# A change to a kernel

A Trainium2 kernel in Tile. Each change is traced through the code before it is run; then its result is given, and at the end why.

## The inputs

From the reference program:

~~~python
D_MODEL = 1024
BATCH = 1
SEQ = 512
DEPTH = 1
GRID_W = 64
CTX_LEN = 256
N_DIR = 2
GDN_HEADS = 8
GDN_DK = 128
GDN_DV = 128
GDN_CHUNK = 64
CONV_K = 3
HGRN_HEADS = 8
HGRN_DK = 128
HGRN_DV = 128
HGRN_CHUNK = 64
D_FF = 4 * D_MODEL
EPS = 1e-6
QKV_W = GDN_HEADS * (2 * GDN_DK + GDN_DV)
IN_WIDTHS = (
    QKV_W,
    GDN_HEADS * GDN_DV,
    N_DIR * GDN_HEADS,
    N_DIR * GDN_HEADS,
    N_DIR * HGRN_HEADS * HGRN_DK,
    HGRN_HEADS * HGRN_DK,
    HGRN_HEADS * HGRN_DV,
    HGRN_HEADS * HGRN_DV,
    2 * D_MODEL,
)
IN_TOTAL = sum(IN_WIDTHS)
kernel_name = "hybrid_gdn_hgrn2_dit_block"
_drawn_inputs = setup_inputs
def setup_inputs(seed: int = 0) -> dict:
    key = jax.random.key(seed)
    ks = jax.random.split(key, 20)
    f32 = jnp.float32
    def nrm(k, shape, scale):
        return scale * jax.random.normal(k, shape, f32)
    dt = jnp.exp(jax.random.uniform(ks[10], (DEPTH, N_DIR, GDN_HEADS), f32,
                                    float(np.log(1e-3)), float(np.log(1e-1))))
    return {
        "x": nrm(ks[0], (BATCH, SEQ, D_MODEL), 1.0),
        "c": nrm(ks[1], (BATCH, D_MODEL), 1.0),
        "ctx": nrm(ks[2], (BATCH, CTX_LEN, D_MODEL), 1.0),
        "c_ctx": nrm(ks[3], (D_MODEL,), 1.0),
        "w_ada": nrm(ks[4], (DEPTH, D_MODEL, 6 * D_MODEL), 0.5 * D_MODEL ** -0.5),
        "b_ada": nrm(ks[5], (DEPTH, 6 * D_MODEL), 0.02),
        "norm_g": 1.0 + nrm(ks[6], (DEPTH, 4, D_MODEL), 0.02),
        "w_in": nrm(ks[7], (DEPTH, D_MODEL, IN_TOTAL), D_MODEL ** -0.5),
        "conv_w": nrm(ks[8], (DEPTH, CONV_K, CONV_K, QKV_W), 1.0 / CONV_K),
        "gdn_a_log": jnp.log(jax.random.uniform(ks[9], (DEPTH, N_DIR, GDN_HEADS), f32, 1.0, 16.0)),
        "gdn_dt_bias": dt + jnp.log(-jnp.expm1(-dt)),
        "gdn_norm_w": 1.0 + nrm(ks[11], (DEPTH, GDN_DV), 0.02),
        "hgrn_lb_logits": nrm(ks[12], (DEPTH + 1, N_DIR, HGRN_HEADS * HGRN_DK), 0.5),
        "hgrn_norm_w": 1.0 + nrm(ks[13], (DEPTH, HGRN_DV), 0.02),
        "w_branch_a": nrm(ks[14], (DEPTH, GDN_HEADS * GDN_DV, D_MODEL), (GDN_HEADS * GDN_DV) ** -0.5),
        "w_branch_b": nrm(ks[15], (DEPTH, HGRN_HEADS * HGRN_DV, D_MODEL), (HGRN_HEADS * HGRN_DV) ** -0.5),
        "w_out": nrm(ks[16], (DEPTH, D_MODEL, D_MODEL), D_MODEL ** -0.5),
        "w_mlp_in": nrm(ks[17], (DEPTH, D_MODEL, D_FF), D_MODEL ** -0.5),
        "w_mlp_out": nrm(ks[18], (DEPTH, D_FF, D_MODEL), D_FF ** -0.5),
    }
def setup_inputs(seed=0):
    import zlib
    import numpy as np
    out = dict(_drawn_inputs(seed))
    spreads = {}
    factors = {'ctx': 3.489,
     'c_ctx': 5.464,
     'norm_g': 4.098,
     'gdn_norm_w': 8.0,
     'hgrn_lb_logits': 6.091,
     'hgrn_norm_w': 8.0}
    for name, (base, spread) in spreads.items():
        noise = np.random.default_rng([zlib.crc32(name.encode()), seed]).standard_normal(out[name].shape)
        drawn = base * np.exp(spread * noise) if base else spread * noise
        out[name] = jnp.asarray(drawn.astype(out[name].dtype))
    for name, factor in factors.items():
        out[name] = (out[name] * factor).astype(out[name].dtype)
    return out
~~~

## The kernel

This version passes the check below. Parts that the changes do not touch are left out, as marked.

~~~python
from contextlib import ExitStack
from heapq import heappop, heappush
from itertools import cycle
import numpy as np
import concourse.bacc as bacc
import concourse.bass as bass
import concourse.tile as tile
from concourse import mybir
from concourse.bass_utils import run_bass_kernel_spmd
F32 = mybir.dt.float32
F32R = mybir.dt.float32r
BF16 = mybir.dt.bfloat16
# ... lines 13 to 16 left out
PSUM = bass.MemoryType.PSUM
DRAM = bass.MemoryType.DRAM
P = 128
NK = 8
TL, TC = 512, 256
T = TL + TC
NB, NBL = 6, 4
NH = 8
EPS = 1e-6
LEVELS = (1, 2, 4, 8, 16, 32, 64)
OQ, OK_, OV, OGA, OA, OF, OQB, OI, OGB, OMG = 0, 1024, 2048, 3072, 4096, 4128, 6176, 7200, 8224, 9248
ORDER_DENSE = [('k', 0), ('f0', 0), ('qb', 0), ('gb', 0), ('k', 2), ('k', 1), ('k', 4), ('k', 3), ('k', 5), ('f1', 1), ('f0', 1), ('ib', 0), ('ib', 1), ('f1', 0), ('k', 6), ('k', 7), ('q', 0), ('qb', 1), ('v', 0), ('gb', 2), ('gb', 1), ('ga', 0), ('q', 1), ('f1', 2), ('f0', 2), ('v', 1), ('qb', 2), ('ga', 1), ('f0', 3), ('f1', 3), ('qb', 3), ('v', 2), ('q', 2), ('ib', 2), ('ib', 3), ('ga', 2), ('gb', 3), ('f0', 4), ('qb', 4), ('q', 3), ('f1', 5), ('ib', 4), ('ib', 5), ('f0', 5), ('v', 3), ('gb', 4), ('f1', 4), ('ga', 3), ('qb', 5), ('q', 4), ('gb', 5), ('f0', 6), ('v', 4), ('f1', 6), ('ga', 4), ('qb', 6), ('ib', 6), ('ib', 7), ('q', 5), ('gb', 6), ('f0', 7), ('f1', 7), ('v', 5), ('qb', 7), ('ga', 5), ('q', 7), ('gb', 7), ('q', 6), ('v', 6), ('ga', 6), ('v', 7), ('mg', 0), ('ga', 7), ('mg', 1), ('mg', 2), ('mg', 4), ('mg', 3), ('mg', 6), ('mg', 12), ('mg', 7), ('mg', 5), ('mg', 8), ('mg', 10), ('mg', 13), ('mg', 11), ('mg', 9), ('mg', 15), ('mg', 14)]
ADA_FROM, ADA_STEP = 40, 1.9
WHOLE = [[4, 5, 6, 7], [0, 1, 2, 3, 4], [], []]
LAG, GAP, LAST = [0, 0, 1, 1], [0, 0, 0, 0], 0
# ... lines 32 to 37 stand in the diff
TOP = 1200
NRAW = 2
NSPLIT = 4
def uses():
    ada = [("ada", s, j) for s in range(12) for j in range(4)]
    names, late = ada[:16], ada[16:]
    for i, n in enumerate(ORDER_DENSE + [(w, c) for w in ("wb", "wa") for c in range(NK)]):
        names.append(n)
        if late and i >= ADA_FROM + ADA_STEP * (32 - len(late)):
            names.append(late.pop(0))
    names += [("wo", k) for k in range(NK)]
    names += [("m1", c) for c in range(NSPLIT)] * 2 + [("m1", c) for c in range(NSPLIT, 16)]
    names += [("m2", 0, ch, p) for ch in range(2) for p in range(8)]
    names += [("m1", c) for c in range(16, 32)]
    names += [("m2", 1, ch, p) for ch in range(2) for p in range(8)]
    return names
def ada_tiles(s):
    return [2 * s, 2 * s + 1, 8 + 2 * s, 9 + 2 * s] if s < 4 else list(range(4 * s, 4 * s + 4))
PIECES = {n: i for i, n in enumerate(dict.fromkeys(uses()))}
def colpiece(w, c0):
    return w[:, c0 : c0 + P].reshape(NK, P, P).transpose(1, 0, 2).reshape(P, NK * P)
def pack_weights(d):
    w_in, ada = d["w_in"][0], d["w_ada"][0]
    out = np.empty((len(PIECES), P, NK * P), np.float32)
    offs = {"k": OK_, "q": OQ, "v": OV, "ga": OGA, "f0": OF, "f1": OF + 1024, "qb": OQB, "ib": OI, "gb": OGB, "mg": OMG}
# ... lines 63 to 93 left out
def pack_consts():
# ... lines 95 to 118 left out
    for l, w in enumerate(LEVELS):
# ... lines 120 to 122 left out
    s = np.zeros((64, 34), np.float32)
    s[:32, :32] = np.eye(32)
    s[32:, :32] = np.eye(32)
    s[0, 32] = s[2, 32] = s[1, 33] = s[3, 33] = 1.0
    return s
# ... lines 128 to 138 stand in the diff
    @staticmethod
# ... lines 140 to 145 stand in the diff
        for c in x.shape[1:]:
            n *= c
        return n
    @staticmethod
    def packets(x):
        n, run = 1, 1
        dims = list(x.ap)
        for s, c in dims:
            n *= c
        for s, c in reversed(dims if bass.MemoryType.DRAM in str(x.space) else dims[1:]):
# ... lines 156 to 159 left out
    def cost(self, e, op, o, ins, kw, start):
        n = max([self.free(x) for x in [o] + ins[:1]])
        ps = any(bass.MemoryType.PSUM in str(x.space) for x in [o] + ins)
        if e == "pe":
            if op == "transpose":
                return 0.11
# ... lines 166 to 183 stand in the diff
            return op != "memset"
        if any(bass.MemoryType.PSUM in str(x.space) for x in [o] + ins):
            return False
        return op in ("tensor_copy", "tensor_scalar", "tensor_tensor", "scalar_tensor_tensor")
    def note(self, e, op, a, kw):
        aps = [x for x in list(a) + list(kw.values()) if hasattr(x, "tensor") and hasattr(x, "ap")]
        o, ins = aps[0], aps[1:]
        t = [x for x in a if x in TABLES]
# ... lines 192 to 198 stand in the diff
            self.t["dma"] = max(start + 1.0, self.t["dma"]) + (r * 9 + by * 0.037) / 14000
            fin = self.t["dma"] + 1.4
        else:
            c = self.cost(e, op, o, ins, kw, start)
            if e == "pe":
# ... lines 204 to 206 left out
                    c *= 1.8
            fin = start + c
            if e in self.lock and self.shared(e, op, o, ins):
                q = self.lock["pool" if e == "dve" else "dve"]
                if q > start:
# ... lines 212 to 221 stand in the diff
        self.real, self.name, self.clock, self.engine = real, name, clock, real.engine
    def __getattr__(self, op):
        f = getattr(self.real, op)
        def call(*a, **kw):
            r = f(*a, **kw)
            if self.clock.on:
                self.clock.note(self.name, op, a, kw)
            return r
        return call
def block(ctx: ExitStack, tc, xT, ctxT, x, wp, wab, vec, consts, small, alog, dtb, out, dbg=None):
    nc = tc.nc
    clk = Clock()
    pe, act, dve, pool, sp = (Engine(e, n, clk) for e, n in ((nc.tensor, "pe"), (nc.scalar, "act"), (nc.vector, "dve"), (nc.gpsimd, "pool"), (nc.sync, "sp")))
    dbg = dbg or {}
    cp = ctx.enter_context(tc.tile_pool(name="cp", bufs=1))
    wpool = ctx.enter_context(tc.tile_pool(name="wpool", bufs=2))
    ps = ctx.enter_context(tc.tile_pool(name="ps", bufs=1, space=PSUM))
# ... lines 239 to 246 stand in the diff
    def lb(name):
        return bank(next(lbs), 1, name)
    def gb(name):
        return bank("g", 1, name)
    def dump(name, t):
# ... lines 252 to 254 left out
    with tc.high_priority(offset=3 * TOP):
# ... lines 256 to 261 left out
    ones = cp.tile([P, P], F32, name="ones")
    dve.memset(ones, 1.0)
    colw = cp.tile([P, 1], F32, name="colw")
    dve.memset(colw, 1.0 / P)
    colr = cp.tile([P, 1], F32R, name="colr")
    act.copy(colr, colw)
    epst = cp.tile([P, 1], F32, name="epst")
    dve.memset(epst, EPS)
    hp = ctx.enter_context(tc.tile_pool(name="hp", bufs=1, side="right", reuse_waits="tile"))
# ... lines 271 to 279 left out
    wh = hctx.enter_context(tc.tile_pool(name="wh", bufs=1, side="right", reuse_waits="tile"))
    wk = wctx.enter_context(tc.tile_pool(name="wk", bufs=1, reuse_waits="tile"))
    def stage(name, shape=(P, T)):
        return wk.tile(list(shape), F32, tag="st", bufs=2, name=name)
    xs = []
    with tc.high_priority(offset=3 * TOP):
# ... lines 286 to 304 left out
    def cut(eng=dve):
        if loaded and (p2s or loaded[0][0] not in RES):
            n, raw = loaded.pop(0)
            if n in RES:
                hi, lo = (p2s[0].tile([P, NK * P], F32R, tag=f"u{2 * n[1] + i - 4}", bufs=1, name="wres") for i in range(2))
            elif n in ORDER_DENSE[2:4]:
                hi, lo = (q.tile([P, NK * P], F32R, tag=t, bufs=2 if t == "qBF" else 1, name=t) for q, t in (((wk, "pA"), (wk, "alo")) if n == ORDER_DENSE[2] else ((wh, "qBF"), (wh, "hk"))))
            else:
                hi = wpool.tile([P, NK * P], F32R, tag="whi", bufs=2, name="whi")
                lo = wpool.tile([P, NK * P], F32R, tag="wlo", bufs=2, name="wlo")
# ... lines 315 to 319 left out
    def weights(n, ahead=True):
# ... lines 321 to 325 left out
        m, hi, lo = ready.pop(0)
# ... lines 327 to 330 left out
    def split(x, hi, lo, eng=None):
        act.copy(hi, x)
        (eng or dve).tensor_tensor(lo, x, hi.bitcast(F32), ALU.subtract)
    def mm3g(out, wh, wl, xh, xl, c0, c1, start=True, stop=True, nk=NK):
# ... lines 335 to 346 left out
    with tc.high_priority(offset=3 * TOP):
# ... lines 348 to 364 left out
    sq2 = wh.tile([P, 2, T], F32, tag="hk", bufs=1, name="sq")
# ... lines 366 to 385 left out
    def scale(k):
        (dve if k in XDVE else pool).tensor_tensor(xs[k], xs[k], rstd, ALU.mult)
    def modulate(s):
        row = lb("adarow")
        for k in range(NK):
# ... lines 391 to 394 left out
            else:
                hi = wk.tile([P, 512], F32R, tag=(t := next(his)), bufs=2 if t[0] == "X" else 1, name="ahi")
                act.copy(hi, raw)
                p, t = next(los)
                lo = p.tile([P, 512], F32R, tag=t, bufs=2 if t == "hA" else 1, name="alo")
                dve.tensor_tensor(lo, raw, hi.bitcast(F32), ALU.subtract)
                pe.matmul(row[:4, :], cst[:, k, :], hi, start=k == 0, stop=False)
                pe.matmul(row[:4, :], cst[:, k, :], lo, start=False, stop=k == NK - 1)
            yield
        with tc.high_priority(offset=TOP):
            rs = stage("rs")[:4, :512]
            act.copy(rs, row[:4, :])
        yield
        with tc.high_priority(offset=TOP):
            ada_end(s, rs, row)
            k2 = slice(2 * s, 2 * s + 2)
            dve.tensor_scalar(gsc[:, k2, :], mod[:, 8 + 2 * s : 10 + 2 * s, :], 1.0, None, ALU.add)
            dve.tensor_tensor(gsc[:, k2, :], gsc[:, k2, :], percol(vt[:, V_NORM + 2 * s : V_NORM + 2 * s + 2], 2), ALU.mult)
        for k in range(2 * s, 2 * s + 2):
            full = wk.tile([P, T], F32, tag=f"d{k % 2}", bufs=1, name="full")
            with tc.high_priority(offset=HPRI):
                for j, c0, c1 in ((0, 0, TL), (1, TL, T)):
                    act.activation(hh[k][:, c0:c1], xs[k][:, c0:c1], AF.Identity, bias=mod[:, k, j : j + 1], scale=gsc[:, k, j : j + 1])
                    (dve if k in FDVE else pool).tensor_scalar(full[:, c0:c1], xs[k][:, c0:c1], gsc[:, k, j : j + 1], mod[:, k, j : j + 1], ALU.mult, ALU.add)
                dve.tensor_tensor(hl[k], full, hh[k].bitcast(F32), ALU.subtract)
    finished, blocked, heap, seq = {}, [], [], [0]
    def push(at, prio, gen):
        seq[0] += 1
        heappush(heap, (at, prio, seq[0], gen))
# ... lines 424 to 441 stand in the diff
        a = max(clk.t["dve"], clk.now, clk.lock["pool"]) + 0.17 + n / 960
        b = max(clk.t["pool"], clk.now, clk.lock["dve"]) + 0.12 + n * 0.00225
        return dve if ps or a < b + FAVOUR * (0.12 + n * 0.00225) else pool
    N96 = [P, NB, 16]
    ab = cp.tile([P, 32], F32, name="ab")
# ... lines 447 to 449 left out
    def strengths():
# ... lines 451 to 459 left out
        act.copy(wabs[:, :, 0:32], wab3)
        act.activation(ab[:, 0:16], ab[:, 0:16], AF.Exp)
        dve.tensor_tensor(wabs[:, :, 32:64], wab3, wabs.bitcast(F32)[:, :, 0:32], ALU.subtract)
# ... lines 463 to 522 left out
        act.copy(rows_[:, 0, :], pgr[:96, :P])
# ... lines 524 to 533 left out
    def load_grow(t, h, d, nb, e):
        sp.dma_start(t[:, :nb, :].rearrange("p n c -> p (n c)"), AP(grow.tensor, grow.offset + (e * 16 + d * 8 + h) * NB * P, [[0, P], [1, nb * P]]))
    NZ = 2
    zp = [wk.tile([P, 10, 66], F32, tag=f"zp{i}", bufs=1, name=f"zp{i}") for i in range(NZ)]
    zc = [wk.tile([P, 258], F32, name=f"zc{i}") for i in range(NZ)]
# ... lines 539 to 547 stand in the diff
            act.copy(zc[i][:, 1:257], b[:, :TC])
    def conv_stream():
        for c in range(24):
            yield [("copied", c)] + ([("ctail", c - 2)] if c > 1 else [])
            t, both, ti, dst, dst_t = convs[c]
            i = c % NZ
            w = vt[:, V_CONV + ti * 9 : V_CONV + ti * 9 + 9]
            acc = wk.tile([P, T], F32, tag="acc", bufs=2, name="acc")
            a3 = acc[:, :TL].rearrange("p (r c) -> p r c", r=8)
            for t in range(9):
                src = zp[i][:, t // 3 : t // 3 + 8, t % 3 : t % 3 + 64]
                if t == 0:
                    act.activation(a3, src, AF.Copy, scale=w[:, 0:1])
                    if both:
                        act.activation(acc[:, TL:], zc[i][:, 0:256], AF.Copy, scale=w[:, 3:4])
                    yield there(acc)
                    continue
                dve.scalar_tensor_tensor(a3, src, w[:, t : t + 1], a3, ALU.mult, ALU.add)
                yield "dve"
            if both:
                for t in range(1, 3):
                    src = zc[i][:, t : t + 256]
                    dve.scalar_tensor_tensor(acc[:, TL:], src, w[:, 3 + t : 4 + t], acc[:, TL:], ALU.mult, ALU.add)
                    yield "dve"
            tails.append(acc)
            finish(("taps", c))
    def conv_tails():
        for c in range(24):
            yield [("taps", c)]
            name, both, ti, dst, dst_t = convs[c]
            acc = tails[c]
            n = T if both else TL
            sg = wk.tile([P, T], F32, tag="sg", bufs=1, name="sg")
            act.activation(sg[:, :n], acc[:, :n], AF.Sigmoid)
            yield
            either(n).tensor_tensor(acc[:, :n], acc[:, :n], sg[:, :n], ALU.mult)
            yield
            if dst is not None:
                sp.dma_start(dst, acc[:, :n])
            if dst_t is not None:
                tr = wk.tile([P, T], F32, tag="sg", bufs=1, name="tr")
                dve.transpose(tr, acc)
                yield there(tr)
                to_rows(tr, dst_t)
            finish(("ctail", c))
            finish(name)
# ... lines 594 to 605 left out
    ms_d = dr.tile([16, TL], F32, name="ms_d")
# ... lines 607 to 656 left out
    def solve(bt):
# ... lines 658 to 666 left out
            t_ = wk.tile([96, 2, j, n], F32, tag="pT", bufs=1, name="pT")
# ... lines 668 to 676 left out
    def levels(h):
        wc16 = wk.tile([P, NB, 16], F32, tag="wc", bufs=1, name="wc")
        sp.dma_start(wc16, AP(W_d.tensor, W_d.offset + h * NB * P * 16, [[16, P], [P * 16, NB], [1, 16]]))
        X = [wk.tile([P, NB, P], F32, tag=f"{'X' if h % 3 < 2 else 'd'}{d}", bufs=2 if h % 3 < 2 else 1, name=f"X{d}") for d in range(2)]
        for n0 in (0, 3):
# ... lines 682 to 740 left out
            act.copy(V64[32:64, :, 0:32], nt[32:64])
            act.copy(V64[64:96, :, 32:64], nt[64:96])
            yield there(V64, O64)
            y = mmu(O64, V64, 64, "y64")
            act.copy(U64[32:64, :, 0:32], n_[0:32])
            act.copy(U64[64:96, :, 32:64], n_[96:128])
            act.copy(Xf[0:32, :, 32:64], n_[32:64])
            act.copy(Xf[64:96, :, 96:128], n_[96:128])
            act.copy(Xb[32:64, :, 0:32], n_[0:32])
            act.copy(Xb[96:128, :, 64:96], n_[64:96])
            yield there(y)
            act.copy(yz[0:64, :, 64:128], y[0:64])
            act.copy(yz[64:128, :, 0:64], y[64:128])
            yield there(yz, U64)
            n_ = mmu(yz, U64, 64, "n64")
            yield there(n_)
            act.copy(Xf[0:64, :, 64:128], n_[0:64])
            act.copy(Xb[64:128, :, 0:64], n_[64:128])
            yield
# ... lines 760 to 783 stand in the diff
        yield [("cut", i)]
        m, hi, lo = ready.pop(0)
        assert m == n, (m, n)
        return i, hi, lo
    def used(i):
        finish(("used", i), max(clk.t["pe"], clk.now))
    def loader():
        i = nload[0]
        while queue:
            if i >= NRAW:
                yield [("raw", i - NRAW)]
            load()
            finish(("loaded", i))
            i += 1
            yield 0.0
    def cutter():
        i, n = ncut[0], npre
        his = [0, 1]
        while loaded or queue:
            yield [("loaded", i)]
            name, raw = loaded[0]
            if name in RES:
                return
            if name[0] == "ada":
                loaded.pop(0)
                if name[2] == 0 and name[1] > 4:
                    yield [("flushed", name[1] - 1)]
                yield from ada(*name[1:], raw)
                finish(("raw", i))
            else:
                if len(his) > 1:
                    yield [("used", his[-2])]
                loaded.pop(0)
                hi = wpool.tile([P, NK * P], F32R, tag="whi", bufs=2, name="whi")
                act.copy(hi, raw)
                yield
                lo = wpool.tile([P, NK * P], F32R, tag="wlo", bufs=2, name="wlo")
                either(1024).tensor_tensor(lo, raw, hi.bitcast(F32), ALU.subtract)
                ready.append((name, hi, lo))
                finish(("raw", i))
                his.append(n)
                finish(("cut", n))
                n += 1
            i += 1
    CONV, TWO = {"q": 0, "k": 8, "v": 16}, ("f0", "f1", "k", "v", "ib")
# ... lines 829 to 832 left out
    def product(name, n=None):
        kind, h = name
        two = kind in TWO
        if kind in CONV:
            dst = {"q": (q_d[h], None), "k": (kT_d[h], kt_d[h]), "v": (None, vt_d[h])}[kind]
            c = len(convs)
            convs.append((name, two, CONV[kind] + h, *dst))
            def first(a):
# ... lines 841 to 854 stand in the diff
        def gates(p, c):
            if kind == "ib":
                act.copy(st[0][:, c], p)
                return
            act.activation(st[0][:, c], p, AF.Sigmoid)
            act.activation(st[1][:, c], p, AF.Sigmoid, scale=-1.0)
        def first(a):
            st.extend(stage(kind) for _ in range(1 + two))
# ... lines 863 to 868 left out
            if kind == "mg":
                yield
            elif kind == "qb":
# ... lines 872 to 874 left out
            else:
                yield there(s)
                w = V_GW if kind == "ga" else V_HW
                dve.scalar_tensor_tensor(s, a, vt[:, w : w + 1], s, ALU.mult, ALU.mult)
                yield there(s)
            sp.dma_start({"qb": qb_d, "ga": gs_d, "gb": gs_d, "mg": mg_d}[kind][h + 8 * (kind == "gb")], s)
            finish(name)
        def second(b):
# ... lines 883 to 885 left out
            if kind == "ib":
# ... lines 887 to 889 left out
                finish(name)
# ... lines 891 to 893 left out
            finish(name)
        return first, second
    def dense(n):
        i, hi, lo = yield from piece(n)
        na, a = yield from dbank("pl")
        outs = None
# ... lines 900 to 911 stand in the diff
        hi, lo = weights(n, False)
        a, b = mk("pl"), None
        g = [mm3g(a, hi, lo, hh, hl, 0, TL)]
        if kind in TWO:
            b = mk("pc")
            g.append(mm3g(b[:, :TC], hi, lo, hh, hl, TL, T))
# ... lines 918 to 939 stand in the diff
        if not GB:
            GB.append(bank("g", 1, "gg"))
        gg = GB[0][:, 256 * i : 256 * i + 256]
        def ob(name):
            return bank("ol"[i], 1, name)
# ... lines 945 to 948 left out
        if i:
            two = [[x[:, k, :] for k in range(2)] for x in (wk.tile([P, 2, TL], F32, tag=t, bufs=1, name=t) for t in ("pA", "alo"))]
        else:
            two = [[wk.tile([P, TL], F32, tag=f"{t}{d}", bufs=1, name=t) for d in range(2)] for t in ("at", "qg")]
        attn, qg = [[x.rearrange("p (n c) -> p n c", n=NBL) for x in y] for y in two]
# ... lines 954 to 957 left out
        for d in range(2):
            sp.dma_start(attn[d], D_d[h, d])
            load_grow(qg[d], h, d, NBL, 1)
        yield there(vs)
        for n in range(NB):
            act.activation(vs[:, n, :], vs[:, n, :], AF.Copy, scale=skn[:, h, n : n + 1])
        yield there(vs, kt, kT)
        X = Xs[h]
# ... lines 966 to 977 left out
        for st in range(NB):
            at = [((4, 5, 0, 1, 2, 3), (5, 4, 3, 2, 1, 0))[d][st] for d in range(2)]
# ... lines 980 to 998 left out
            for v, tag, sc in ((vk, "vk", sK), (vn, "R", sD)):
                for d, n in enumerate(at):
                    if st >= 2 if v is vn else st < NB - 1:
                        t = wk.tile([P, P], F32, tag=f"{tag}{i}{d}", bufs=1, name=tag)
                        act.activation(t, gg[:, d * P : d * P + P], AF.Copy, scale=sc[:, h, d, n : n + 1])
                        v.append(t)
            if st >= 2:
                if o is None:
                    yield [("mix", h)]
                    o = ob("og")
                for d, n in enumerate(at):
# ... lines 1010 to 1012 left out
            if st < NB - 1:
                for d, n in enumerate(at):
                    pe.matmul(gg[:, d * P : d * P + P], kt[:, n * P : n * P + P], vk[d], start=True, stop=True)
            if st >= 2:
                for d, n in enumerate(at):
                    todo -= 1
                    pe.matmul(o[:, n * P : n * P + P], vn[d], attn[d][:, n, :], start=False, stop=todo == 0)
            if st < NB - 1:
                yield there(gg)
                for d, n in enumerate(at):
                    if st:
                        dve.scalar_tensor_tensor(S[d], S[d], dto[:, n, col[d]], gg[:, d * P : d * P + P], ALU.mult, ALU.add)
                    else:
                        S[d] = wk.tile([P, P], F32, tag=f"S{i}{d}", bufs=1, name="S")
                        act.copy(S[d], gg[:, d * P : d * P + P])
# ... lines 1028 to 1037 stand in the diff
            act.copy(t, o)
            dump(f"oa{h}", t)
        finish(("gdn", h))
    Hs = {}
    def la_(name):
        return bank("ha", 1, name)
    def sb_(name):
        return bank("hb", 1, name)
    def hgrn(h):
        kFB = wh.tile([P, 2, T], F32, tag="kFB", bufs=1, name="kFB")
        T1 = wh.tile([P, 2, T], F32, tag="T1", bufs=1, name="T1")
        q = wh.tile([P, TL], F32, tag="qh", bufs=1, name="qh")
# ... lines 1050 to 1055 left out
        for d in range(2):
            act.activation(T1[:, d, :], T1[:, d, :], AF.Identity, bias=lbt[:, d * 8 + h : d * 8 + h + 1], scale=olb[:, d * 8 + h : d * 8 + h + 1])
        yield there(kFB)
        for d in range(2):
            act.activation(kFB[:, d, :], kFB[:, d, :], AF.Copy, scale=olb[:, d * 8 + h : d * 8 + h + 1])
# ... lines 1061 to 1117 left out
    def states(h):
# ... lines 1119 to 1131 left out
        for d, n in enumerate((0, 3)):
            pe.matmul(p0[:, (2 + d) * P : (3 + d) * P], kt[d][:, n, :], v[:, n, :], start=False, stop=d == 1)
        yield
        for d in range(2):
            act.copy(S[d][0], p0[:, d * P : d * P + P])
# ... lines 1137 to 1139 left out
        p1 = sb_("hS1")
        for st in (1, 2):
            for d, n in enumerate((st, 3 - st)):
# ... lines 1143 to 1147 left out
        o = sb_("oh")
        for n in range(NBL):
            pe.matmul(o[:, n * P : n * P + P], v[:, n, :], A[:, n, :], start=n == 0, stop=False)
        for st in range(NBL):
            for d, n in enumerate((st, 3 - st)):
                ns = slice(n * P, n * P + P)
                pe.matmul(o[:, ns], S[d][st], qBF[:, 1 - d, ns], start=False, stop=st == NBL - 1 and d == 1)
        yield
# ... lines 1156 to 1162 stand in the diff
            dump(f"ob{h}", t)
        finish(("hgrn", h))
    def start():
        mks = (dn, hb, lambda n: bank("g", 1, n), lambda n: bank("o", 1, n))
        sets = [modulate(s) for s in range(4)]
        with tc.high_priority(offset=2 * TOP):
            squares()
        for k in range(NK):
            next(sets[0])
# ... lines 1172 to 1175 left out
        next(sets[0])
        scale(0)
        scale(1)
        cut()
        cut()
        four = [dense_first(t, mk) for t, mk in zip(ORDER_DENSE, mks)]
        for s in range(1, 4):
            todo = 8 if s > 1 else 0
            for k in range(NK):
                if k == LAG[s] and s > 1:
                    next(sets[s - 1])
                if k == LAG[s] + 1:
                    next(sets[s - 1], None)
                    scale(2 * s)
                    scale(2 * s + 1)
                next(sets[s])
                if todo and k >= GAP[s]:
                    next(four[-todo % 4])
                    todo -= 1
            for _ in range(todo):
                next(four[-todo % 4])
                todo -= 1
        next(sets[3])
        for k in range(8):
            if k == LAST:
                next(sets[3], None)
            next(four[k % 4])
        return four
    def dense_stream(four):
        npiece[0] = len(four)
        for i, (t, g) in enumerate(zip(ORDER_DENSE, four)):
            while True:
                try:
                    next(g)
                except StopIteration as e:
                    a, b = e.value
                    break
                yield "pe"
# ... lines 1214 to 1222 stand in the diff
            yield from ada_flush()
        for w, nrm in (("wb", 1), ("wa", 0)):
            yield [("norm", nrm)]
            if nrm:
                m0.extend(parts(hp, [("h0", 3), ("h1", 3)], F32, "m0") + [wk.tile([P, TL], F32, tag=f"X{i}", bufs=2, name="m0") for i in range(2)])
            else:
                m = parts(hp, [(f"h{i}", 3) for i in range(2, 8)], F32R, "m")
                mh.extend(m[:NK])
                ml.extend(m[NK : 2 * NK])
            yh, yl = ys[nrm]
            for c in range(NK):
                i, hi, lo = yield from piece((w, c))
                g = wk.tile([P, TL], F32, tag=next(gtags), bufs=1, name="gt")
                sp.dma_start(g, mg_d[8 * nrm + c])
                na, a = yield from dbank("br")
# ... lines 1238 to 1255 stand in the diff
            act.copy(mh[c], g)
            yield there(mh[c])
            dve.tensor_tensor(ml[c], g, mh[c].bitcast(F32), ALU.subtract)
        finish(("branch", nrm, c))
    ada_sum = [None, None]
    def ada(s, j, raw):
        if j == 0:
            ada_sum[0] = wk.tile([P, 512], F32, tag="pT", bufs=1, name="asum")
        t = ada_sum[0]
        for kk in range(2):
# ... lines 1266 to 1268 left out
            else:
                dve.scalar_tensor_tensor(t, raw[:, kk * 512 : kk * 512 + 512], c, t, ALU.mult, ALU.add)
# ... lines 1271 to 1273 left out
    def ada_flush():
        if ada_sum[1] is None:
# ... lines 1276 to 1278 left out
        n, pt = yield from dbank("adat")
# ... lines 1280 to 1337 left out
    def constants():
        con = consts.rearrange("p (n c) -> p n c", c=P)
        sp.dma_start(K, con[:, :1, :])
        tri.append(wk.tile([P, 2, P], F32, tag="gT", bufs=1, name="tri"))
# ... lines 1342 to 1354 left out
        dve.tensor_tensor(lm, le[:, 0:16], le[:, 16:32], ALU.add)
        dve.reciprocal(lm, lm)
        dve.tensor_tensor(lbt, le[:, 0:16], lm, ALU.mult)
        dve.tensor_scalar(olb, lbt, -1.0, 1.0, ALU.mult, ALU.add)
# ... lines 1359 to 1363 left out
    def gram_stream():
        yield from constants()
        yield from strengths()
        for h in range(NH):
            yield [("k", h)]
            yield from gram(h)
    def solve_stream():
        for bt in range(4):
            yield [("gram", 2 * bt), ("gram", 2 * bt + 1)]
            yield from solve(bt)
    def levels_stream():
        for h in range(NH):
            yield [("solve", h // 2)] + ([("gram", NH - 1)] if h > 1 else []) + ([("gdn", h - 3)] if h > 2 else [])
            yield from levels(h)
# ... lines 1378 to 1383 stand in the diff
            yield [("f0", h), ("f1", h), ("qb", h)] + ([("hgrn", h - 2)] if h > 1 else [])
            yield from hgrn(h)
    def states_stream():
        for h in range(NH):
            yield [("hlev", h), ("ib", h)]
            yield from states(h)
        yield from norm(1)
    def norm_stream():
        yield [("gdn", h) for h in range(NH)]
        yield from norm(0)
# ... lines 1394 to 1397 left out
    with tc.manual_schedule(engines={x.engine for x in MANUAL(pe, act, dve, pool, sp)}):
        clk.on = True
        for i in range(len(loaded)):
            finish(("loaded", ncut[0] + i), 0.0)
        for i in range(npre):
            finish(("raw", i), 0.0)
        main = dense_stream(four)
        done = [False]
# ... lines 1406 to 1412 stand in the diff
        while not done[0]:
            resume()
        clk.on = False
    gains()
    wctx.close()
    p2 = ctx.enter_context(tc.tile_pool(name="p2", bufs=1, reuse_waits="tile"))
    p2s.append(p2)
# ... lines 1420 to 1423 left out
    def half(ch):
        return slice(ch * 512, ch * 512 + 512)
    def mmt(o, xh, xl, wh_, wl_, b, start, stop):
        for i, (st, w) in enumerate(((xh, wh_), (xh, wl_), (xl, wh_))):
            for ch, a in enumerate(o):
                pe.matmul(a, st[:, tokens(b)], w[:, half(ch)], start=start and i == 0, stop=stop and i == 2)
    def square_sum(ss, i, t):
        act.activation(junk, t, AF.Square, accum_out=ss[:, i : i + 1])
        if i == 0:
            dve.tensor_scalar(ss[:, 0:1], ss[:, 0:1], 1.0 / 1024, EPS, ALU.mult, ALU.add)
    def inv_rms(ss):
        act.activation(ss[:, 2:3], ss[:, 1:2], AF.Sqrt, bias=ss[:, 0:1], scale=1.0 / 1024)
# ... lines 1436 to 1459 left out
        for ch in range(2):
# ... lines 1461 to 1463 left out
    def residual(b, t, r):
        s2 = sums()
        for ch in range(2):
# ... lines 1467 to 1470 left out
        for ch in range(2):
# ... lines 1472 to 1477 left out
            hi, lo = h2h[ch][:, :, tokens(b)], h2l[ch][:, :, tokens(b)]
# ... lines 1479 to 1484 left out
    for b in (2, 3):
        o = [bank("go"[i], 1, "wo") if b == 2 else hb("wo") for i in range(2)]
        for ch in range(2):
            for k in range(NK):
                w = [t[:, half(ch)] for t in wo[k]]
                mmt(o[ch : ch + 1], mh[k], ml[k], *w, b, k == 0, k == NK - 1)
# ... lines 1491 to 1493 left out
    sf = [sums() for _ in range(NBL)]
    for hf in range(2):
        us = [p2.tile([P, 1024], F32R, tag=f"u{i}", bufs=1, name="u") for i in range(16)]
        uh, ul = ([us[c // 2 * 2 + i][:, half(c % 2)] for c in range(16)] for i in range(2))
        def inner(c, c0, c1):
            hi, lo = weights(("m1", 16 * hf + c))
            a = dn("m1")[:, : c1 - c0]
            mm3(a, hi, lo, hh2, hl2, c0, c1)
# ... lines 1502 to 1505 left out
        n = 0 if hf else NSPLIT
        for c0, c1 in ((0, TL // 2), (TL // 2, TL)):
            for c in range(n):
                inner(c, c0, c1)
# ... lines 1510 to 1516 stand in the diff
                ws.append(weights(("m2", hf, ch, p)))
                if p < end:
                    todo = [(b, p, i) for i in range(2) for b in range(NBL)]
                elif p < 7:
                    continue
                else:
                    todo = [(b, q, i) for b in range(NBL) for q in range(end, 8) for i in range(2)]
# ... lines 1524 to 1527 left out
            for b in range(NBL):
                a = acc[b][:, half(ch)]
                if hf == 0:
                    act.copy(a, o[b])
                    continue
                dve.tensor_tensor(a, o[b], a, ALU.add)
                square_sum(sf[b], ch, a)
                (dve if ch and b == NBL - 1 else pool).tensor_tensor(a, a, g3b[:, half(ch)], ALU.mult)
                if ch == 0:
# ... lines 1537 to 1569 left out
~~~

## The check

Each version is built for the chip and then run in the instruction-level simulator with its race detector on. The run must end, and the outputs must be finite and agree with the reference within bounds. A version can fail by a data race, a semaphore race, a deadlock, NaN or inf, wrong values, a read of memory that it has not written, or a refusal by the build. The simulator fills memory that was never written with NaN and refuses most reads of bytes that still belong to an earlier tile. Tile gives a tile its slot at its first write; tiles of one tag take their slots in the order in which the code first writes them, while other ready work may be reordered; a deadlock over slots is found when the kernel is built. The race detector takes semaphore waits and drains, with what follows from them, as order. Queue order serves between TensorE's matmuls and transposes, except in the row-tile case below; on another engine it does not order a compute instruction's write after an earlier compute instruction's read, whatever the distance. It also counts as data races, when nothing orders them, two engines on one PSUM bank and 32-partition quadrant, reads included; two matmuls from different row tiles of one tiling mode into one bank and quadrant; and two Pool instructions in which different Q7 cores both read or both write the same 16 partitions, the cores being counted from each operand's start partition. A wait on an engine's compute instruction covers its earlier compute instructions. Most reads of SBUF or PSUM bytes last written under another tensor's name are refused, padding included.

## Change 1, to the kernel above

~~~diff
--- before.py
+++ after.py
@@ -32,6 +32,7 @@
 XDVE, FDVE = (0, 1), (0, 1, 6, 7)
 HPRI = 600
 POOL_LO = [('m1', 20), ('m1', 8), ('m1', 6), ('m1', 12), ('m2', 1, 0, 2), ('m2', 1, 0, 1), ('m2', 0, 0, 4), ('m1', 13), ('m2', 1, 1, 3), ('m1', 21), ('m1', 9), ('m1', 30), ('m1', 1), ('m1', 19), ('m2', 0, 0, 6), ('m2', 1, 1, 2), ('m2', 0, 1, 3), ('m2', 1, 1, 0), ('m2', 1, 1, 5), ('m1', 31)]
+SLACK = (0.50, 0.50)
 FAVOUR = 0.50
 def MANUAL(pe, act, dve, pool, sp):
     return pe, act, dve, pool, sp
@@ -128,11 +129,12 @@
 def sub(t, off, dims):
     return AP(t.tensor, t.offset + off, [list(t.ap[0])] + [list(x) for x in dims])
 COLD = (1.7, 3.0)
+TAIL = {"dve": 0.085, "act": 0.1}
 TABLES = (AF.Exp, AF.Sigmoid, AF.Sqrt, AF.Ln)
 class Clock:
     def __init__(self):
         self.t = dict.fromkeys(("pe", "act", "dve", "pool", "sp", "dma"), 0.0)
-        self.there, self.now, self.end, self.on = {}, 0.0, 0.0, False
+        self.there, self.by, self.now, self.end, self.on = {}, {}, 0.0, 0.0, False
         self.loaded = None
         self.lock = {"dve": 0.0, "pool": 0.0}
         self.cold = 0.0
@@ -140,6 +142,9 @@
     def key(x):
         n = x.tensor.name
         return (n, x.offset // 256) if n.startswith("gg") else n
+    def at(self, x, e):
+        k = self.key(x)
+        return self.there.get(k, 0.0) - (0.04 if self.by.get(k) == e else 0.0)
     @staticmethod
     def free(x):
         n = 1
@@ -166,18 +171,19 @@
             m = self.free(ins[1])
             if ins[1].dtype == F32R:
                 return m * 0.000452 if m >= 256 else 0.11
-            return 2 * max(0.112, m * 0.00084)
+            return 0.112 + m * 0.00087 if m <= 128 else m * 0.00168
         if e == "act":
-            return 0.2 + n / 1200 + (0.19 if "accum_out" in kw else 0)
+            scaled = any(hasattr(kw.get(x), "tensor") for x in ("scale", "bias"))
+            return (0.17 if ps else 0.2) + 0.08 * scaled + n / 1200 + (0.2 if "accum_out" in kw else 0)
         if e == "pool":
             return 0.12 + n * (0.00225 if op == "tensor_tensor" else 0.0011)
         if op in ("tensor_copy", "tensor_scalar", "memset"):
-            return 0.22 + n / (960 if ps else 1920)
-        if op == "scalar_tensor_tensor":
-            return 0.24 + n / 960
+            return 0.2 + n / (960 if ps else 1920)
+        if op in ("scalar_tensor_tensor", "copy_predicated"):
+            return 0.21 + n / 960
         if op == "reciprocal":
             return 0.15 + n / 120
-        return 0.17 + n / 960
+        return 0.15 + n / 960
     @staticmethod
     def shared(e, op, o, ins):
         if e == "pool":
@@ -192,7 +198,7 @@
         if t and t[0] != self.loaded:
             self.loaded = t[0]
             self.t[e] = max(self.t[e], self.now) + 1.3
-        start = max([self.t[e], self.now] + [self.there.get(self.key(x), 0.0) for x in ins])
+        start = max([self.t[e], self.now] + [self.at(x, e) for x in ins])
         if e == "sp":
             self.t[e] = start + 0.35
             r, by = max(self.packets(o), self.packets(ins[0]))
@@ -212,10 +218,12 @@
                     fin = max(fin, q + c - (0.2 if e == "dve" else 0.1))
                 self.lock[e] = fin
             self.t[e] = fin
+            self.t[e] -= TAIL.get(e, 0.0)
             fin += 0.17 if e == "pe" else 0.07
-        self.there[self.key(o)] = fin
-        if "accum_out" in kw:
-            self.there[self.key(kw["accum_out"])] = fin
+        for x in (o, kw.get("accum_out")):
+            if x is not None:
+                self.there[self.key(x)] = fin
+                self.by[self.key(x)] = e
         self.end = max(self.end, fin)
 class Engine:
     def __init__(self, real, name, clock):
@@ -239,8 +247,9 @@
     dr = ctx.enter_context(tc.tile_pool(name="dr", bufs=1, space=DRAM))
     def bank(tag, bufs, name, n=512, p=P):
         return ps.tile([p, n], F32, tag=tag, bufs=bufs, name=name)
+    dns = cycle(("da", "db"))
     def dn(name):
-        return bank("d", 2, name)
+        return bank(next(dns), 1, name)
     def hb(name):
         return bank(next(hbs), 1, name)
     hbs, lbs = cycle(("ha", "hb")), cycle(("l", "v"))
@@ -424,18 +433,20 @@
     def finish(key, at=None):
         finished[key] = clk.end if at is None else at
     def have(keys):
-        return all(k in finished for k in keys)
+        return (any if isinstance(keys, tuple) else all)(k in finished for k in keys)
+    def since(keys):
+        return (min if isinstance(keys, tuple) else max)(finished[k] for k in keys if k in finished)
     def resume():
         at, prio, _, gen = heappop(heap)
         clk.now = clk.end = max(clk.now, at)
         w = next(gen, "end")
-        if isinstance(w, list):
+        if isinstance(w, (list, tuple)):
             blocked.append((w, prio, gen))
         elif w != "end":
-            push(clk.end if w is None else max(clk.now, clk.t[w]) if isinstance(w, str) else clk.now + w, prio, gen)
+            push(clk.end + SLACK[0] if w is None else max(clk.now, clk.t[w]) if isinstance(w, str) else clk.now + w + SLACK[1] * (w > 0), prio, gen)
         for b in [b for b in blocked if have(b[0])]:
             blocked.remove(b)
-            push(max([clk.now] + [finished[k] for k in b[0]]), *b[1:])
+            push(max(clk.now, since(b[0]) if b[0] else 0.0), *b[1:])
     def there(*tiles):
         return max([0.0] + [clk.there.get(clk.key(t), 0.0) - clk.now for t in tiles])
     def either(n, ps=False):
@@ -539,9 +550,9 @@
     yz = wk.tile([P, 3, P], F32, name="yz")
     for t in zp + zc + [yz]:
         pool.memset(t, 0.0)
-    convs, tails, ncopied = [], [], [0]
-    def conv_copy(a=None, b=None):
-        i = ncopied[0] % NZ
+    convs, tails = [], []
+    def conv_copy(c, a=None, b=None):
+        i = c % NZ
         if a is not None:
             act.copy(zp[i][:, 1:9, 1:65], a.rearrange("p (r c) -> p r c", r=8))
         if b is not None:
@@ -760,24 +771,34 @@
         Xs[h] = X
         finish(("levels", h))
     Xs = {}
-    jobs, nbank, npiece = [], [0], [0]
-    def later(key, gen):
-        jobs.append((key, gen))
-        finish(("job", len(jobs) - 1))
-    def job_stream():
+    jobs, nbank, npiece = ([], []), [0], [0]
+    held = {"da": ("ev", 1), "db": ("ev", 1), "g": ("ev", ("first", 2, 0)), "o": ("ev", ("first", 3, 0))}
+    given = []
+    def later(key, gen, conv=False):
+        jobs[conv].append((key, gen))
+        finish(("job", conv, len(jobs[conv]) - 1))
+    def job_stream(conv):
         n = 0
         while True:
-            yield [("job", n)]
-            key, gen = jobs[n]
+            yield [("job", conv, n)]
+            key, gen = jobs[conv][n]
             yield from gen
-            finish(("ev", key))
+            if ("ev", key) not in finished:
+                finish(("ev", key))
             n += 1
     def dbank(name):
         n = nbank[0]
         nbank[0] += 1
-        if n > 1:
-            yield [("ev", n - 2)]
-        return n, dn(name)
+        while True:
+            free = [(finished[k], t) for t, k in held.items() if finished.get(k, 1e9) <= clk.now]
+            if free:
+                t = min(free)[1]
+                held[t] = ("ev", n)
+                return n, bank(t, 1, name)
+            yield tuple(held.values())
+    def claim():
+        given.extend(held.pop(t) for t in ("g", "o") if t in held)
+        return given
     def piece(n):
         i = npiece[0]
         npiece[0] += 1
@@ -841,14 +862,12 @@
                 if c >= NZ:
                     yield [("taps", c - NZ)]
                 yield there(a)
-                conv_copy(a=a)
+                conv_copy(c, a=a)
                 if not two:
-                    ncopied[0] += 1
                     finish(("copied", c))
             def second(b):
                 yield there(b)
-                conv_copy(b=b)
-                ncopied[0] += 1
+                conv_copy(c, b=b)
                 finish(("copied", c))
             return first, second
         st = []
@@ -900,12 +919,12 @@
         for _ in mm3g(a, hi, lo, hh, hl, 0, TL):
             yield "pe"
         outs = product(n)
-        later(na, outs[0](a))
+        later(na, outs[0](a), n[0] in CONV)
         if n[0] in TWO:
             nb, b = yield from dbank("pc")
             for _ in mm3g(b[:, :TC], hi, lo, hh, hl, TL, T):
                 yield "pe"
-            later(nb, outs[1](b))
+            later(nb, outs[1](b), n[0] in CONV)
         used(i)
     def dense_first(n, mk):
         kind = n[0]
@@ -918,22 +937,30 @@
         for x in zip(*g):
             yield
         return a, b
-    def last(o, row, mk, gs, sq, more=None):
+    def last(o, row, mk, gs, sq, hi, lo, more=None):
         sp.dma_start(gs, gs_d[row])
         act.activation(sq, o, AF.Square)
+        if more is None:
+            act.activation(hi, o, AF.Square)
         yield there(gs)
         dve.tensor_tensor(gs, o, gs, ALU.mult)
-        yield there(sq, gs)
+        if more is not None:
+            yield there(sq)
+            either(TL).tensor_tensor(sq, sq, more, ALU.add)
+            yield there(sq)
+            act.copy(hi, sq)
+        yield there(gs)
         sp.dma_start(z_d[row], gs)
+        yield there(hi)
+        either(TL).tensor_tensor(lo, sq, hi.bitcast(F32), ALU.subtract)
+        yield there(lo)
         stat = mk("ostat")
-        both = (sq,) if more is None else (more, sq)
-        for n in range(NBL):
-            for i, x in enumerate(both):
-                pe.matmul(stat[:, n : n + 1], x[:, n * P : n * P + P], ones[:, 0:1], start=i == 0, stop=x is sq)
+        for i, x in enumerate((hi, lo)):
+            pe.matmul(stat[:1, :], colr, x, start=i == 0, stop=i == 1)
         yield there(stat)
-        act.copy(sq[:, 0:NBL], stat[:, 0:NBL])
+        act.copy(sq[:1, :], stat[:1, :])
         yield there(sq)
-        sp.dma_start(ms_d[row].rearrange("(n p) -> p n", p=P), sq[:, 0:NBL])
+        sp.dma_start(ms_d[row : row + 1, :], sq[:1, :])
     GB = []
     def gdn(h):
         i = h % 2
@@ -1028,10 +1055,10 @@
             yield
         yield [("ga", h)]
         if i:
-            a_ = wk.tile([P, 2, TL], F32, tag="alo", bufs=1, name="sq")
-            bufs = (a_[:, 0, :], a_[:, 1, :])
+            a_, b_ = (wk.tile([P, 2, TL], dt, tag=t, bufs=1, name="sq") for t, dt in (("alo", F32), ("pA", F32R)))
+            bufs = (a_[:, 0, :], a_[:, 1, :], b_[:, 0, :], b_[:, 1, :])
         else:
-            bufs = tuple(wk.tile([P, TL], F32, tag=t, bufs=1, name="sq") for t in ("at1", "qg0"))
+            bufs = tuple(wk.tile([P, TL], dt, tag=t, bufs=1, name="sq") for t, dt in (("at1", F32), ("qg0", F32), ("qg1", F32R), ("at0", F32R)))
         yield from last(o, h, ob, *bufs, qT)
         if f"oa{h}" in dbg:
             t = wk.tile([P, TL], F32, tag=f"qT{i}", bufs=1, name="dbo")
@@ -1156,7 +1183,8 @@
         yield [("gb", h)]
         gs = wh.tile([P, TL], F32, tag="hv", bufs=1, name="gsl")
         sq = wh.tile([P, TL], F32, tag="hS", bufs=1, name="sq")
-        yield from last(o, 8 + h, sb_, gs, sq)
+        hk = wh.tile([P, 2, TL], F32R, tag="hk", bufs=1, name="hsq")
+        yield from last(o, 8 + h, sb_, gs, sq, hk[:, 0, :], hk[:, 1, :])
         if f"ob{h}" in dbg:
             t = wh.tile([P, TL], F32, tag="khat", bufs=2, name="dbo2")
             act.copy(t, o)
@@ -1214,9 +1242,9 @@
             used(i)
             outs = product(t)
             keys = (0, 1) if i == 0 else (("first", i, 0), ("first", i, 1))
-            later(keys[0], outs[0](a))
+            later(keys[0], outs[0](a), t[0] in CONV)
             if b is not None:
-                later(keys[1], outs[1](b))
+                later(keys[1], outs[1](b), t[0] in CONV)
         nbank[0] = 2
         for t in ORDER_DENSE[4:]:
             yield from dense(t)
@@ -1238,18 +1266,18 @@
                 for _ in mm3g(a, hi, lo, yh, yl, 0, TL):
                     yield "pe"
                 used(i)
-                later(na, branch(nrm, c, a, g))
+                later(na, branch(nrm, c, a, g, na))
                 yield from ada_flush()
         yield [("branch", 0, NK - 1)]
     m0, mh, ml, ys = [], [], [], {}
     gtags = cycle(("sg", "zp0", "zp1"))
-    def branch(nrm, c, a, g):
+    def branch(nrm, c, a, g, key):
         yield there(a)
         if nrm:
             dve.tensor_tensor(m0[c], g, a, ALU.mult)
         else:
             dve.tensor_tensor(g, g, a, ALU.mult)
-            finish(("ev", 0))
+            finish(("ev", key))
             yield there(g)
             pool.tensor_tensor(g, g, m0[c], ALU.add)
             yield there(g)
@@ -1378,6 +1406,8 @@
     def gdn_stream(i):
         for h in range(i, NH, 2):
             yield [("q", h), ("v", h), ("levels", h)] + ([("gram", NH - 1)] if i else [])
+            if h < 2:
+                yield claim()
             yield from gdn(h)
     def hgrn_stream():
         for h in range(NH):
@@ -1406,7 +1436,7 @@
         def ended():
             yield from main
             done[0] = True
-        for prio, gen in ((5, ended()), (-2, job_stream()), (-1, cutter()), (-1, loader()), (4, conv_stream()), (1, conv_tails()),
+        for prio, gen in ((5, ended()), (-2, job_stream(False)), (-2, job_stream(True)), (-1, cutter()), (-1, loader()), (4, conv_stream()), (1, conv_tails()),
                           (0, gram_stream()), (0, solve_stream()), (0, levels_stream()), (0, gdn_stream(0)), (0, gdn_stream(1)),
                           (0, hgrn_stream()), (0, states_stream()), (0, norm_stream())):
             push(0.0, prio, gen)
@@ -1510,7 +1540,7 @@
         for c in range(n, 16):
             inner(c, 0, TL)
         for ch in range(2):
-            o = [bank(t, n, "m2") for t, n in ((("ha", 1), ("hb", 1), ("l", 1), ("v", 1)), (("d", 2),) * 2 + (("g", 1), ("o", 1)))[ch]]
+            o = [bank(t, n, "m2") for t, n in ((("ha", 1), ("hb", 1), ("l", 1), ("v", 1)), (("da", 1), ("db", 1), ("g", 1), ("o", 1)))[ch]]
             end = 6 if hf and ch else 7
             ws = []
             for p in range(8):
~~~

### Trace

1. Hunks in order.
 - `SLACK` is added.
 - `TAIL`, `by`, `at` and the cost constants alter the issue model only.
 - PSUM tag `d` (2 buffers) becomes `da` and `db` (1 each).
 - `have`/`since`/`resume` accept tuples as "any".
 - `conv_copy` takes `c`, and `ncopied` goes.
 - Jobs split into two queues, `dbank` picks among `da`, `db`, `g`, `o`, and `claim` retires `g` and `o`.
 - `last` gets `hi`, `lo`, `colr` and a one-row `ms_d` store.
 - gdn scratch becomes `at1,qg0,qg1,at0` or `alo,pA`. hgrn adds a tile of tag `hk`.
 - `branch` finishes its own key. `gdn_stream` claims. Two job streams are pushed. `m2` takes `da,db`.

2. PSUM count. Tags are `da, db, ha, hb, l, v, g, o`, 8 one-bank tags of 512 fp32, and the old set was 2+6. The 8 banks are exactly filled. The last hunk asks for four distinct tags, and no `"d"` remains in printed code.

3. Clock. `at(x, e)` subtracts 0.04 from a predicted time, and `TAIL` shortens `t[e]`. These numbers choose issue order and the engine in `either`. Semaphores come from the traced accesses. `copy_predicated` needs only `n`. Order must therefore be safe through keys, which the next steps test.

4. First pieces. `mks = (dn, hb, g, o)`. Piece 0 is `('k',0)`, of two parts: `dn("pl")` and `dn("pc")` land on `da` and `db` in some order, with keys 0 and 1. `held` gives both tags `("ev", 1)`. Both jobs are conv jobs in one FIFO, so ev 1 follows ev 0 and either assignment is covered. Piece 1 (`f0`) takes `ha`, `hb`. Piece 2 (`qb`) is on `g` with key `("first",2,0)`, and piece 3 (`gb`) on `o` with `("first",3,0)`. Both match `held`.

5. `dbank` trips. `nbank` is 2. The first call at `('k',2)` returns a tag whose key is finished at or before `clk.now`, otherwise it yields the tuple. Could it spin? `have` wakes it on any finished key, `since` is the minimum finished time, and the push is at `max(clk.now, since)`, so on resumption that key passes `<= clk.now`. If the tuple included `g` and `claim` removed it meanwhile, the loop re-reads `held` and waits on `da`, `db`. It does not spin. The chosen tag is overwritten with `("ev", n)` before return, so no tag is lent twice. In a middle trip, an `f1` part a on `g` and part b on `da` have separate keys, and each bank is lent again only after its job has issued its reads.

6. Claim. The first of h = 0, 1 pops `g` and `o`, and the yielded list waits for "all" of both last keys. The other stream gets the same `given`. `GB.append(bank("g", ...))` and `ob` come after it. Could those keys stay unfinished? They belong to jobs that wait only for `taps` or data. `taps` wait for `copied` and `ctail`, none of which wait for gdn. No cycle is visible. Whether some other stream calls `gb(...)` while dense holds `g` lies in left-out lines.

7. Job queues. `first` and `second` of one piece go to the same queue because `n[0] in CONV` is the same for both. `st` is filled in `first` and read in `second`, in order. Stage tag `st` is taken from the non-conv stream, so two streams do not interleave on it. Conv index `c` is `len(convs)` at `product`, and `later` follows in the same order, so `c % NZ` equals the old counter. `first` for c=2 waits for taps 0. `ada_flush` obtains `n` from `dbank`, and how it finishes that key is left out. `later` keeps its two-argument form.

8. Branch. Old `finish(("ev", 0))` released nothing new. Now `finish(("ev", key))` follows `dve.tensor_tensor(g, g, a, ALU.mult)`, the last access of `a`. The next writer of that bank is issued later and its tile waits for that read. The guard `if ("ev", key) not in finished` keeps the earlier time. For `nrm` 1 the job stream finishes the key.

9. `last` operands. `act.activation(hi, o, AF.Square)` and `act.copy(hi, sq)` write F32R. `lo` is F32R written by a subtract, the form `split` uses. `colr` is [P,1] F32R written by ACT. `stat[:1, :]` is 512 fp32 in one bank, with start then stop. `either(TL)` may choose Pool, but `sq`, `more`, `hi` and `lo` are all SBUF, so Pool never touches PSUM. `stat` reuses `o`'s one slot: its first matmul comes after both Squares and the multiply, which are already issued. The debug copies of `o` after `last` run only with `dbg`. Row 0 of `sq` is overwritten after the `lo` subtract, a tracked dependency. `ms_d[row : row + 1, :]` is [1,512] against `sq[:1, :]`, the same token order as `(n p)`.

10. Scale. Old `ones[:, 0:1]` gave a sum; `colr` holds 1/P, so `ms_d` now holds sum/128. The reader in `norm` is left out and not changed. Does this break values? If the reader divides by 128 again, both branch outputs grow by about 11.3 together, since gdn and hgrn rows both pass through `last`. What follows is linear in them: `branch` multiplies by `g`, adds `m0`, then comes the `wo` product. `square_sum` and `inv_rms` exist, and `residual(b, t, r)` takes an argument that looks like a reciprocal rms, so a common factor would cancel, leaving only a larger effective epsilon. For gdn, `more` is scaled with the squares and keeps its ratio. The printed lines do not prove a wrong output, but this stays a real risk.

11. gdn scratch. For i=0, `at1, qg0, qg1, at0` are the four tags of `attn` and `qg`, and their last matmul reads are issued in the `st` loop before `last`. For i=1, `alo` and `pA` are [P,2,TL], the same size, each with two halves. The next head of that parity starts after `last`. No live tile shares them in printed code.

12. hgrn scratch. `hk` in `wh` has one buffer. `states(h)` runs beside `hgrn(h+1)`, because `hgrn_stream` waits only for h-2. If `hgrn(h+1)` wrote an `hk` tile that is read later, `hsq` would wait for readers issued behind it, a slot deadlock. The use of `hk` within `hgrn` and any wait before it are left out, so the question stays open.

13. Weighing. Bank lending, job order and operand rules close. The open risks are the 1/P factor, which the later normalisation likely absorbs, then `hk` overlap, then a hidden `gb` user. The riskiest new access is a dense tile on `g` or `o` near the first gdn, closed by `yield claim()`. No printed line yields a definite failure, so a pass is forecast with moderate confidence.

Verdict before the run: it passes the check (chance of passing: 57 in 100).

### Result

The version deadlocked.

~~~text
DeadlockException: Deadlock detected!
Tile pT_4861 (needed by I-4862, InstTensorTensor from kernel.py::234) is waiting for a slot of tag 'pT' (without tag= or offset=, a tile's tag is its name) of pool 'wk' (bufs=1); all of that tag's slots are held by asum_4583.
If the tiles on a line above must be live at the same time, raise bufs= for their tag or give some of them another tag.
  line 1595, in kernel: with tile.TileContext(nc, schedule_with_timeline_sim=True) as tc:
~~~

## Trying a fix

The message names tag `pT` of pool `wk`, one buffer. `pT_4861`, written by I-4862, a tensor_tensor at line 234, needs the slot that `asum_4583` holds. Line 1595 only opens the TileContext. `solve` allocates `pT`. `ada` allocates `asum` at `j == 0`, accumulates over later pieces and keeps it for `ada_flush`. The cutter waits only for the previous flush, never for a solve, so the new write precedes accesses that release `asum`. The change's bank choice in `dbank` and the `SLACK` delay likely moved these streams together. A repair must order both users. Since `wa` waits for `norm(0)`, hence every solve, all solves should precede the first late `asum`. Separately, `colr` stores sum/128 for an unchanged reader; scaling the copy by `P` restores the sum.

~~~diff
--- before.py
+++ after.py
@@ -828,6 +828,6 @@
             if name[0] == "ada":
                 loaded.pop(0)
-                if name[2] == 0 and name[1] > 4:
-                    yield [("flushed", name[1] - 1)]
+                if name[2] == 0:
+                    yield [("solve", 3)] + ([("flushed", name[1] - 1)] if name[1] > 4 else [])
                 yield from ada(*name[1:], raw)
                 finish(("raw", i))
@@ -959,5 +959,5 @@
             pe.matmul(stat[:1, :], colr, x, start=i == 0, stop=i == 1)
         yield there(stat)
-        act.copy(sq[:1, :], stat[:1, :])
+        act.activation(sq[:1, :], stat[:1, :], AF.Copy, scale=float(P))
         yield there(sq)
         sp.dma_start(ms_d[row : row + 1, :], sq[:1, :])
~~~

All `k` pieces precede the first late `ada` piece, so `solve(3)` can finish while the cutter waits. Every printed `pT` use by `solve` then precedes `asum`, and no memory is added. The copy's factor 128 is exact and keeps the reader's old scale. Risks are a hidden wait in `gram` or `solve`, another hidden `pT` user, and the open `hk` overlap with `hsq`. The shifted issue order could also expose another shared tag, so confidence is moderate. Chance of passing: 52 in 100.

The patched version passed the check.

The pass confirms that making set 4 wait for `("solve", 3)` cures the slot deadlock, which is found in the build; the patched version was not run on a chip. Line 234 is the call in the `Engine` wrapper, so the message does not say which stream wrote `pT_4861`; that it was `solve` rests on the printed allocation, and any other user of `pT` would stand in left-out lines. It gives up overlap between late `ada` sets and solves, and keeps the change's lending. The scaled copy was not tested alone. "The cutter waits only for the previous flush" is false: it also waits for `("loaded", i)`, and set 4 waited for no flush. "A repair must order both users" is too strict: the message also allows more buffers or another tag. What `ada_flush` does rests on left-out lines.

## Why change 1 failed

Under `tc.manual_schedule` a one-slot tag shared by two streams needs an issue order in which one stream does not write its tile, while the other's is live, ahead of an instruction on the same engine that has to run before the slot is freed. Under `tc.manual_schedule` the model clock's resumptions become the issue order, and a new tile can take the slot only after the old tile's last access. Before the change, too, no printed key ordered solves against late sets; as far as the printed lines show, the estimated times kept them apart.

On a chip. The build stops while the instructions are being ordered, so no program exists and nothing reaches a chip.

The trace in hindsight. Step 3 went wrong. It said "Order must therefore be safe through keys, which the next steps test", but the later steps tested mainly bank lending, job order and `last`. The solve and `ada` streams were never compared, and step 13 listed as open only the 1/P factor, `hk` and a hidden `gb` user. Printed code showed the unguarded sharing: `tag="pT", bufs=1` stands in both, and no printed wait relates set 4 to a solve. That the interleaving really occurs needed the run.

Step 9 says "both Squares" read `o`. That holds for hgrn; in gdn only one Square and the multiply read it, and the ordering still holds. Step 12's extra `hk` tile is also in the patched version, which passed. Step 10's 1/P factor is undone there by `scale=float(P)`, so the pass does not settle whether the factor alone would have broken values.

To carry over. When a change retimes the model clock that orders manually scheduled streams, list each tag whose slots two streams share, such as `pT`. Require keys, direct or through other streams, that keep one stream's tile from needing a slot that the other's live tile holds, or give the tag enough buffers or one user its own tag.
